# Conv input weights: the low parts built by a negated copy and an accumulating DMA instead of a Vector subtraction, with fewer convolution taps on TensorE

A Trainium2 kernel in raw Bass, reviewed for correctness before it was run.

## The reference

~~~python
import math
import jax, jax.numpy as jnp
from jax import lax
import numpy as np
D_MODEL = 1024
BATCH = 1
SEQ = 512
DEPTH = 4
CHUNK = 64
N_META = 16
N_MIXERS = 3
N_POOL_LAYERS = (DEPTH + 2) // 3
N_DIFF_LAYERS = (DEPTH + 1) // 3
N_CONV_LAYERS = DEPTH // 3
POOL_WINDOWS = (2, 4, 8, 16)
POOL_GROUP = D_MODEL // len(POOL_WINDOWS)
DA_HEADS = 8
DA_HEAD_DIM = D_MODEL // (2 * DA_HEADS)
Q_BLOCK = 128
REL_BUCKETS = 32
REL_MAX_DIST = 128
CONV_WIDTH = 31
FFN_HIDDEN = ((8 * D_MODEL + 3 * 256 - 1) // (3 * 256)) * 256
RMS_EPS = 1e-6
LN_EPS = 1e-5
SUBLN_EPS = 1e-5
kernel_name = 'hybrid_pool_diffattn_conformer_trunk'
def rmsnorm(x, g, eps=RMS_EPS):
    xf = x.astype(jnp.float32)
    y = xf * lax.rsqrt(jnp.mean(xf * xf, axis=-1, keepdims=True) + eps)
    return (y * g.astype(jnp.float32)).astype(x.dtype)
def layernorm(x, g, b, eps=LN_EPS):
    xf = x.astype(jnp.float32)
    mu = jnp.mean(xf, axis=-1, keepdims=True)
    var = jnp.mean(jnp.square(xf - mu), axis=-1, keepdims=True)
    y = (xf - mu) * lax.rsqrt(var + eps)
    return (y * g.astype(jnp.float32) + b.astype(jnp.float32)).astype(x.dtype)
def chunk_id(pos):
    return jnp.where(pos < N_META, 0, 1 + (pos - N_META) // CHUNK)
def t5_bucket(rel):
    half = REL_BUCKETS // 2
    max_exact = half // 2
    offset = jnp.where(rel > 0, half, 0)
    n = jnp.abs(rel)
    log_ratio = jnp.log(jnp.maximum(n, 1).astype(jnp.float32) / max_exact) / math.log(REL_MAX_DIST / max_exact)
    large = jnp.minimum(max_exact + (log_ratio * (half - max_exact)).astype(jnp.int32), half - 1)
    return offset + jnp.where(n < max_exact, n, large)
def trailing_mean(xg, win):
    L = xg.shape[1]
    cs0 = jnp.pad(jnp.cumsum(xg.astype(jnp.float32), axis=1), ((0, 0), (1, 0), (0, 0)))
    lagged = jnp.pad(cs0, ((0, 0), (win, 0), (0, 0)))[:, 1:L + 1]
    count = jnp.minimum(jnp.arange(1, L + 1), win).astype(jnp.float32)[None, :, None]
    return (cs0[:, 1:] - lagged) / count
def pool_mixer(h, w, b, scale):
    B_, L, _ = h.shape
    groups = []
    for g, win in enumerate(POOL_WINDOWS):
        hg = h[..., g * POOL_GROUP:(g + 1) * POOL_GROUP]
        groups.append(trailing_mean(hg, win).astype(h.dtype) - hg)
    pooled = jnp.stack(groups, axis=2)
    mixed = jnp.einsum('blgc,gcd->blgd', pooled, w).reshape(B_, L, D_MODEL)
    return (mixed + b) * scale
def diff_attention(h, w_qkv, w_o, lq1, lk1, lq2, lk2, subln_g, rel_bias_table, lam_init):
    B_, L, _ = h.shape
    q, k, v = jnp.split(h @ w_qkv, 3, axis=-1)
    Lp = -(-L // Q_BLOCK) * Q_BLOCK
    pad = ((0, 0), (0, Lp - L), (0, 0))
    q = jnp.pad(q, pad).reshape(B_, Lp, DA_HEADS, 2, DA_HEAD_DIM)
    k = jnp.pad(k, pad).reshape(B_, Lp, DA_HEADS, 2, DA_HEAD_DIM)
    v = jnp.pad(v, pad).reshape(B_, Lp, DA_HEADS, 2 * DA_HEAD_DIM)
    f32 = jnp.float32
    lam = (jnp.exp(jnp.sum(lq1.astype(f32) * lk1.astype(f32)))
           - jnp.exp(jnp.sum(lq2.astype(f32) * lk2.astype(f32))) + lam_init)
    key_pos = jnp.arange(Lp, dtype=jnp.int32)
    key_chunk = chunk_id(key_pos)
    n_blk = Lp // Q_BLOCK
    qb = q.reshape(B_, n_blk, Q_BLOCK, DA_HEADS, 2, DA_HEAD_DIM).transpose(1, 0, 2, 3, 4, 5)
    scale = DA_HEAD_DIM ** -0.5
    def one_block(args):
        qi, blk = args
        q_pos = blk * Q_BLOCK + jnp.arange(Q_BLOCK, dtype=jnp.int32)
        s = jnp.einsum('bqhcd,bkhcd->bhcqk', qi, k).astype(f32) * scale
        bias = rel_bias_table.astype(f32)[t5_bucket(key_pos[None, :] - q_pos[:, None])]
        s = s + bias.transpose(2, 0, 1)[None, :, None]
        mask = key_chunk[None, :] <= chunk_id(q_pos)[:, None]
        p = jax.nn.softmax(jnp.where(mask, s, -jnp.inf), axis=-1)
        wts = p[:, :, 0] - lam * p[:, :, 1]
        return jnp.einsum('bhqk,bkhe->bqhe', wts.astype(v.dtype), v)
    o = lax.map(one_block, (qb, jnp.arange(n_blk, dtype=jnp.int32)))
    o = o.transpose(1, 0, 2, 3, 4).reshape(B_, Lp, DA_HEADS, 2 * DA_HEAD_DIM)[:, :L]
    o = rmsnorm(o, subln_g, SUBLN_EPS) * (1.0 - lam_init)
    return o.reshape(B_, L, D_MODEL) @ w_o
def conformer_conv(h, w_in, b_in, dw_w, dw_b, ln_g, ln_b, w_out, b_out):
    a, gate = jnp.split(h @ w_in + b_in, 2, axis=-1)
    u = a * jax.nn.sigmoid(gate)
    u = jnp.pad(u, ((0, 0), (CONV_WIDTH - 1, 0), (0, 0)))
    u = lax.conv_general_dilated(u, dw_w[:, None, :], window_strides=(1,), padding='VALID',
                                 dimension_numbers=('NWC', 'WIO', 'NWC'),
                                 feature_group_count=D_MODEL) + dw_b
    u = jax.nn.silu(layernorm(u, ln_g, ln_b))
    return u @ w_out + b_out
def swiglu_ffn(h, w_gate, w_up, w_down):
    return (jax.nn.silu(h @ w_gate) * (h @ w_up)) @ w_down
def _normal(k, shape, scale):
    return jax.random.normal(k, shape, jnp.float32) * scale
def setup_inputs(seed: int = 0) -> dict:
    key = jax.random.key(seed)
    ks = jax.random.split(key, 32)
    D, F = D_MODEL, FFN_HIDDEN
    return {
        'x': _normal(ks[0], (BATCH, SEQ, D), 1.0),
        'meta_tokens': _normal(ks[1], (N_META, D), 1.0),
        'norm_mix_g': 1.0 + _normal(ks[2], (DEPTH, D), 0.05),
        'norm_ffn_g': 1.0 + _normal(ks[3], (DEPTH, D), 0.05),
        'final_norm_g': 1.0 + _normal(ks[4], (D,), 0.05),
        'rel_bias_table': _normal(ks[5], (REL_BUCKETS, DA_HEADS), 0.5),
        'pool_w': _normal(ks[6], (N_POOL_LAYERS, len(POOL_WINDOWS), POOL_GROUP, POOL_GROUP), POOL_GROUP ** -0.5),
        'pool_b': _normal(ks[7], (N_POOL_LAYERS, D), 0.02),
        'pool_scale': 0.5 + _normal(ks[8], (N_POOL_LAYERS, D), 0.05),
        'attn_w_qkv': _normal(ks[9], (N_DIFF_LAYERS, D, 3 * D), D ** -0.5),
        'attn_w_o': _normal(ks[10], (N_DIFF_LAYERS, D, D), D ** -0.5),
        'attn_lambda_q1': _normal(ks[11], (N_DIFF_LAYERS, DA_HEAD_DIM), 0.1),
        'attn_lambda_k1': _normal(ks[12], (N_DIFF_LAYERS, DA_HEAD_DIM), 0.1),
        'attn_lambda_q2': _normal(ks[13], (N_DIFF_LAYERS, DA_HEAD_DIM), 0.1),
        'attn_lambda_k2': _normal(ks[14], (N_DIFF_LAYERS, DA_HEAD_DIM), 0.1),
        'attn_subln_g': 1.0 + _normal(ks[15], (N_DIFF_LAYERS, 2 * DA_HEAD_DIM), 0.05),
        'conv_w_in': _normal(ks[16], (N_CONV_LAYERS, D, 2 * D), D ** -0.5),
        'conv_b_in': _normal(ks[17], (N_CONV_LAYERS, 2 * D), 0.02),
        'conv_dw_w': _normal(ks[18], (N_CONV_LAYERS, CONV_WIDTH, D), CONV_WIDTH ** -0.5),
        'conv_dw_b': _normal(ks[19], (N_CONV_LAYERS, D), 0.02),
        'conv_ln_g': 1.0 + _normal(ks[20], (N_CONV_LAYERS, D), 0.05),
        'conv_ln_b': _normal(ks[21], (N_CONV_LAYERS, D), 0.02),
        'conv_w_out': _normal(ks[22], (N_CONV_LAYERS, D, D), D ** -0.5),
        'conv_b_out': _normal(ks[23], (N_CONV_LAYERS, D), 0.02),
        'ffn_w_gate': _normal(ks[24], (DEPTH, D, F), D ** -0.5),
        'ffn_w_up': _normal(ks[25], (DEPTH, D, F), D ** -0.5),
        'ffn_w_down': _normal(ks[26], (DEPTH, F, D), F ** -0.5),
    }
def reference(x, meta_tokens, norm_mix_g, norm_ffn_g, final_norm_g, rel_bias_table,
              pool_w, pool_b, pool_scale,
              attn_w_qkv, attn_w_o, attn_lambda_q1, attn_lambda_k1, attn_lambda_q2, attn_lambda_k2, attn_subln_g,
              conv_w_in, conv_b_in, conv_dw_w, conv_dw_b, conv_ln_g, conv_ln_b, conv_w_out, conv_b_out,
              ffn_w_gate, ffn_w_up, ffn_w_down):
    B_ = x.shape[0]
    meta = jnp.broadcast_to(meta_tokens[None].astype(x.dtype), (B_, N_META, D_MODEL))
    h = jnp.concatenate([meta, x], axis=1)
    for i in range(DEPTH):
        mixer, j = i % N_MIXERS, i // N_MIXERS
        y = rmsnorm(h, norm_mix_g[i])
        if mixer == 0:
            y = pool_mixer(y, pool_w[j], pool_b[j], pool_scale[j])
        elif mixer == 1:
            lam_init = 0.8 - 0.6 * math.exp(-0.3 * i)
            y = diff_attention(y, attn_w_qkv[j], attn_w_o[j], attn_lambda_q1[j], attn_lambda_k1[j],
                               attn_lambda_q2[j], attn_lambda_k2[j], attn_subln_g[j], rel_bias_table, lam_init)
        else:
            y = conformer_conv(y, conv_w_in[j], conv_b_in[j], conv_dw_w[j], conv_dw_b[j],
                               conv_ln_g[j], conv_ln_b[j], conv_w_out[j], conv_b_out[j])
        h = h + y
        h = h + swiglu_ffn(rmsnorm(h, norm_ffn_g[i]), ffn_w_gate[i], ffn_w_up[i], ffn_w_down[i])
    return rmsnorm(h[:, N_META:], final_norm_g)
_drawn_inputs = setup_inputs
def setup_inputs(seed=0):
    import zlib
    import numpy as np
    out = dict(_drawn_inputs(seed))
    spreads = {}
    factors = {'conv_b_in': 6.062, 'conv_dw_b': 3.624, 'conv_ln_b': 6.416, 'conv_b_out': 4.35}
    for name, (base, spread) in spreads.items():
        noise = np.random.default_rng([zlib.crc32(name.encode()), seed]).standard_normal(out[name].shape)
        drawn = base * np.exp(spread * noise) if base else spread * noise
        out[name] = __import__('jax').numpy.asarray(drawn.astype(out[name].dtype))
    for name, factor in factors.items():
        out[name] = (out[name] * factor).astype(out[name].dtype)
    return out
~~~

## The kernel before

This version passed the check below.

Parts that the change does not touch are left out, as marked.

~~~python
import math
from contextlib import ExitStack
import numpy as np
import concourse.bass as bass
from concourse import mybir
F32 = mybir.dt.float32
F32R = mybir.dt.float32r
I32 = mybir.dt.int32
ALU = mybir.AluOpType
ACT = mybir.ActivationFunctionType
ds = bass.ds
P = 128
D = 1024
SEQ = 512
META = 16
TOK = META + SEQ
HALF = TOK // 2
NB = D // P
PAIRS = NB // 2
NF = 2816 // P
HEADS = 8
HEAD_DIM = 64
BUCKETS = 32
MAX_DIST = 128
CHUNK = 64
TAPS = 31
TENSOR_TAPS = 13
LAST_TAPS = 15
UPAD = TAPS - 1
WINDOWS = (2, 4, 8, 16)
EDGE = max(WINDOWS)
CUT = 2 * P
OVER = CUT - EDGE + 1
TILES = 5
LAST = 32
TILE_STARTS = (0, P, OVER, OVER + P, TOK - LAST)
TILE_ROWS = (P, P, P, TOK - LAST - OVER - P, LAST)
WIDE = TOK - CUT
BAND0 = TILE_STARTS[-1] - CUT
BAND_N = P + EDGE
FIRST0 = BAND0 + CUT - OVER + WIDE
LOW0 = FIRST0 + CUT
BANDS = LOW0 + EDGE
QT = SEQ // P
RMS_EPS, LN_EPS, SUBLN_EPS = 1e-6, 1e-5, 1e-5
LAM_INIT = 0.8 - 0.6 * math.exp(-0.3 * 1)
SLOT = 1024
SLOTS = 4
HEAD_F = 4
MID_PARTS = 3
LAST_PAIRS = 3
FFN_PAIRS = 2 * MID_PARTS + LAST_PAIRS
LAST_F = 2 * LAST_PAIRS
PRODUCTS = 7
SUB = SLOT // 2
(B11, B21, B22, T3, T1, T4, T2) = range(PRODUCTS)
SPILL = 512 - HALF - META
MASKED = -1e30
LOWEST = -3e38
RSQRT_SEED = 0x5F3759DF
CUBIC = math.sqrt(0.375)
LATE_HEADS = 2
LN_SINGLE = 4
LN_SUMS = tuple(range(LN_SINGLE)) + tuple(range(LN_SINGLE, NB, 2))
REL0 = -(TOK - 1)
REL_N = P - REL0
REL_PITCH = 656
# ... lines 68 to 70 left out
ROWS = 50
(R_POOL0, R_FFN0, R_ATTN, R_FFN1, R_CONV, R_LN, R_FFN2, R_POOL3, R_FFN3) = range(9)
SUMS_OF_ROWS = (R_POOL0,)
SUMS_OF_PAIRS = (R_LN,)
SUMS_OF_SQUARES = (R_FFN0, R_FFN2, R_FFN3)
(H_IN, H_POOL0, H_FFN0, H_ATTN, H_FFN1, H_CONV, H_FFN2, H_POOL3) = range(8)
(Y_POOL0, Y_FFN0, Y_ATTN, Y_FFN1, Y_CONV, Y_FFN2, Y_POOL3, Y_FFN3) = range(8)
SPREADS = (R_FFN0, R_ATTN, R_FFN1, R_CONV, R_LN, R_FFN2, R_FFN3)
# ... lines 79 to 126 left out
class Memory:
    def __init__(self, nc, ctx):
# ... lines 129 to 131 left out
        ctx.enter_context(nc.sbuf_tensor("arena", [P, words], F32))
# ... lines 133 to 246 left out
        self.out_squares = new("out_squares", [P, D])
class Semaphores:
    def __init__(self, sem):
        self.vec_in = sem("vec_in")
        self.lam_in = sem("lam_in")
        self.table_in = sem("table_in")
        self.rel_once_out = sem("rel_once_out")
        self.rel_out = sem("rel_out")
        self.bias_in = sem("bias_in")
        self.gain_in = sem("gain_in")
        self.out_done = sem("out_done")
        self.vec_zeroed = sem("vec_zeroed")
        self.vec_ready = sem("vec_ready")
        self.consts_ready = sem("consts_ready")
        self.rel_ready = sem("rel_ready")
        self.rows_turned = sem("rows_turned")
        self.turned_read = sem("turned_read")
        self.lam_sums = sem("lam_sums")
        self.lam_exps = sem("lam_exps")
        self.hi_ready = sem("hi_ready")
        self.lo_ready = sem("lo_ready")
        self.tile_used = sem("tile_used")
        self.h_ready = sem("h_ready")
        self.sumsq_ready = sem("sumsq_ready")
        self.token_sums = sem("token_sums")
        self.diag_ready = sem("diag_ready")
        self.rstd_sums = sem("rstd_sums")
        self.rstd_ready = sem("rstd_ready")
        self.y_hi_ready = sem("y_hi_ready")
        self.y_ready = sem("y_ready")
        self.gate_ready = sem("gate_ready")
        self.pairs_read = sem("pairs_read")
        self.silu_ready = sem("silu_ready")
        self.hid_ready = sem("hid_ready")
        self.hid_hi_ready = sem("hid_hi_ready")
        self.hidden_ready = sem("hidden_ready")
        self.tok_cleared = sem("tok_cleared")
        self.band_built = sem("band_built")
        self.band_hi_ready = sem("band_hi_ready")
        self.band_ready = sem("band_ready")
        self.bands_out = sem("bands_out")
        self.bands_in = sem("bands_in")
        self.tok_ready = sem("tok_ready")
# ... lines 290 to 379 left out
def trunk(nc, a, out):
# ... lines 381 to 383 left out
    with ctx:
        m = Memory(nc, ctx)
        s = Semaphores(lambda name: ctx.enter_context(nc.semaphore(name)))
        x_in = [ctx.enter_context(nc.semaphore(f"x_in{i}")) for i in range(TILES)]
        raw_in = [ctx.enter_context(nc.semaphore(f"raw_in{i}")) for i in range(SLOTS)]
        ps = ctx.enter_context(nc.psum_tensor("ps", [P, 8, 512], F32))
        rel_once = nc.dram_tensor("rel_once", [HEADS, REL_PITCH], F32, kind="Internal").ap()
        bands_dram = nc.dram_tensor("bands_scratch", [P, 4, BANDS], F32, kind="Internal").ap()
        rel_dram = nc.dram_tensor("rel_scratch", [HEADS, P, REL_PITCH], F32, kind="Internal").ap()
        def vec_col(row, block):
            return m.vec[:, ds(block * ROWS + row, 1)]
        def blk(t, d, t0=0, n=TOK):
            return t[:, ds(d * TOK + t0, n)]
        def halves(ap, half=HALF):
# ... lines 398 to 423 left out
        def _(sp):
# ... lines 425 to 440 left out
            def load(off, i, per, src, at_col, width):
                slot = off % SLOTS
                sp.dma_start(m.w_raw[:, slot, at_col:at_col + width].rearrange("p (k c) -> p k c", k=src.shape[1]),
                             src).then_inc(raw_in[slot], 16)
            def free(off, i, per):
                if off >= SLOTS:
# ... lines 447 to 468 left out
            def load_ffn(layer):
                wg, wu, wd = (a[name][layer] for name in ("ffn_w_gate", "ffn_w_up", "ffn_w_down"))
                part0, down0 = first[f"part{layer}"], first[f"down{layer}"]
                def load_product_pair(i, q):
                    f0 = HEAD_F + 2 * q
                    for slot, (w, f) in enumerate(((wg, f0 + 1), (wg, f0), (wu, f0 + 1), (wu, f0))):
                        if q in (0, 2 * MID_PARTS):
                            sp.wait_ge(s.lo_ready, i * 4 + (part0 + 2 * q + slot + 1))
                        else:
                            sp.wait_ge(s.op_lo, i * 12 + 3 * (2 * pair_of(layer, q) - 1 + slot // 2))
                        load(slot, 0, 4, columns(w, 0, D, i * (4 * P) + f * P), 0, SLOT)
                def load_part(i, j):
# ... lines 481 to 534 left out
        def _(pool):
# ... lines 536 to 618 left out
                        pool.tensor_scalar(t, t, 1.0, 1.875, ALU.mult, ALU.add)
                    else:
                        pool.tensor_scalar(t, t, -0.5, 1.5, ALU.mult, ALU.add)
                    pool.drain()
                    pool.tensor_tensor(r, t, r, ALU.mult)
                    pool.drain()
                for j in range(QT):
                    pool.tensor_scalar(m.o_diag[:, j * P:(j + 1) * P], m.ident[:, :], m.o_r[:, j:j + 1], None, ALU.mult)
                pool.tensor_scalar(m.o_diag[0:META, QT * P:TOK], m.ident[0:META, 0:META], m.o_r[0:META, QT:QT + 1],
                                   None, ALU.mult).then_inc(s.o_diagonal, 1)
            with pool.Fori(1, HEADS - LATE_HEADS + 1) as hd:
                pool.wait_ge(s.scores_read, hd * 5)
                pool.tensor_copy(m.bias_cur[:, :], m.bias[:, ds(hd * TOK, TOK)]).then_inc(s.bias_cur_ready, 1)
                row_factors(hd - 1)
            for hd in range(HEADS - LATE_HEADS + 1, HEADS):
                pool.wait_ge(s.scores_read, hd * 5)
                pool.tensor_copy(m.bias_cur[:, :], m.bias[:, hd * TOK:(hd + 1) * TOK]).then_inc(s.bias_cur_ready, 1)
            sum_squares(R_FFN1, H_ATTN)
            sum_squares(R_CONV, H_FFN1)
            pool.memset(m.cv_sum[:, :], 0.0)
            pool.drain()
            with pool.Fori(0, NB - 1) as d:
                pool.wait_ge(s.cv_ready, d + 1)
                pool.tensor_tensor(m.cv_sum[:, :], m.cv_sum[:, :], blk(m.cv, d), ALU.add).then_inc(s.cv_summed, 1)
                pool.drain()
            sum_squares(R_FFN2, H_CONV)
            pool.wait_ge(s.bands_out, 16)
            pool.wait_ge(s.tile_used, first["down2"] + 1)
            pool.dma_start(m.bands[:, :, :], bands_dram).then_inc(s.bands_in, 16)
            sum_squares(R_POOL3, H_FFN2)
            pool.wait_ge(s.tok_ready, 2)
            for d in range(NB):
                pool.wait_ge(s.y_ready, NB * Y_POOL3 + d + 1)
                pool.tensor_tensor(blk(m.h, d), blk(m.h, d), m.pool_bs[:, 1, d:d + 1].to_broadcast([P, TOK]), ALU.add)\
                    .then_inc(s.h_biased, 1)
            sum_squares(R_FFN3, H_POOL3)
        @block.tensor
        def _(pe):
            def chunk(bank, half, slot, col, x_hi, x_lo, begin, end):
                for w, xs in ((m.w_hi, (x_hi, x_lo)), (m.w_lo, (x_hi,))):
                    for n, x in enumerate(xs):
                        for hf in range(1 if half == SEQ else 2):
                            mm = pe.matmul(ps[:, bank + hf, 0:half], w[:, slot, col:col + P], x(hf),
                                           start=begin and w is m.w_hi and n == 0, stop=end and w is m.w_lo)
                return mm
            def operand(t, k, t0, half):
# ... lines 665 to 690 left out
            def pool_layer(name, which, r, yn, hn):
                t0 = first[name]
                def rows_times_weights(i):
# ... lines 694 to 699 left out
                    for g in range(4):
                        if i == 0:
                            pe.wait_ge(s.lo_ready, t0 + g + 1)
                            pe.wait_ge(s.y_ready, NB * yn + 2 * g + 2)
                        out = ps[0:rows, base + g // 2, (g % 2) * 256:(g % 2 + 1) * 256]
# ... lines 705 to 756 left out
            def pair_layer(name, n, e0, r, yn, hn, t0, half, conv=False, pooled=None):
                tile0 = first[name]
                def head_by_blocks():
                    if pooled is None:
                        pe.wait_ge(s.h_ready, NB * hn + 4)
                    else:
                        for d in range(3):
                            windows(d, pooled, hn)
                    pe.wait_ge(s.lo_ready, tile0 + 2)
                    for k in range(NB):
                        pe.wait_ge(s.y_ready, NB * yn + k + 1)
# ... lines 768 to 775 left out
                def pairs(i, head, pars=range(2)):
                    for par in pars:
# ... lines 778 to 784 left out
                        for c in range(2):
                            t = tile0 + 2 * par + c
                            if conv and c == 1 and not head:
                                pe.wait_ge(s.cv_ready, i * 2 + (par - 1))
                            if head and par == 1 and c == 1:
                                if len(pars) == 1:
                                    spread_rstd(r)
                                pe.wait_ge(s.rstd_ready, r + 1)
                            pe.wait_ge(s.lo_ready, i * 4 + (t + 1))
                            for k in range(NB):
                                if head and par == 0 and c == 0:
# ... lines 796 to 814 left out
                if conv:
                    convolve(n - 1, 1)
            def out_layer(name, hn, x_hi, x_lo, split, per_round, ready, ready0, entry, t0=0, half=HALF):
                tile0 = first[name]
                per = per_round * len(split)
# ... lines 820 to 1164 left out
            def attention_end():
# ... lines 1166 to 1171 left out
                for g in range(2):
                    attn_out(g, HEADS - 2)
                pe.wait_ge(s.lo_ready, first["attn_out"] + 3)
                attn_out(2, 0)
                attn_out(2, 1)
# ... lines 1177 to 1214 left out
            def fill(n):
                for _ in range(n):
                    pe.matmul(ps[:, 0, 0:HALF], m.y_hi[:, 0:P], m.y_hi[:, 0:HALF], start=True, stop=True)
            pe.wait_ge(s.cv_summed, NB - 1)
            for hf in range(2):
                pe.matmul(ps[:, 4 + hf, 0:HALF], m.ones[:, :], m.cv_sum[:, hf * HALF:(hf + 1) * HALF],
                          start=True, stop=False)
            pe.wait_ge(s.cv_ready, NB)
            for hf in range(2):
                mm = pe.matmul(ps[:, 4 + hf, 0:HALF], m.ones[:, :], blk(m.cv, NB - 1, hf * HALF, HALF),
# ... lines 1225 to 1234 left out
            ffn(3, R_FFN3, Y_FFN3, H_POOL3, META, SEQ, pooled=1)
        def ahead(name, n_groups, per_group, rounds):
            t0 = first[name]
            def tiles_of(last, g):
                shift = (rounds - 1) * (n_groups // rounds) * per_group if last else 0
                base = t0 + 2 + g * per_group
                return [(base + c, cols[base + c + shift] if base + c + shift < tiles else 0)
                        for c in range(per_group)]
            return tiles_of
        @block.scalar
        def _(act):
            def split_hi(t, i, per, n):
                if n == 0:
                    return
                slot = t % SLOTS
                act.wait_ge(raw_in[slot], (i * (per // SLOTS) + (t // SLOTS + 1 + pairs_done(first, t))) * 16)
                if t >= SLOTS:
                    act.wait_ge(s.tile_used, i * per + (t - SLOTS + 1))
                act.activation(m.w_hi[:, slot, 0:n], m.w_raw[:, slot, 0:n], ACT.Copy).then_inc(s.hi_ready, 1)
            def y_hi(d, hn, yn, row, t0, n):
                act.wait_ge(s.h_ready, d + (NB * hn + 1))
                act.activation(blk(m.y_hi, d, t0, n), blk(m.h, d, t0, n), ACT.Copy, scale=vec_col(row, d))\
                   .then_inc(s.y_hi_ready, 1)
            def squares(ready, ready0, src, square):
                for d in range(NB):
                    act.wait_ge(ready, ready0 + d + 1)
                    act.activation(blk(square, d), blk(src, d), ACT.Square).then_inc(s.square_ready, 1)
            def rounds(name, groups, per_group, n_rounds, epilogue, peel=False, early=0):
                tiles_of = ahead(name, groups, per_group, n_rounds)
                per_round = groups // n_rounds
                def one(i, last, ahead=0):
                    for g in range(per_round):
                        for t, n in tiles_of(last, g):
                            if not (last and g < early):
                                split_hi(t + ahead, i, per_round * per_group, n)
                        epilogue(i * per_round + g)
                if peel:
                    one(0, False, early)
                if int(peel) < n_rounds - 1:
                    with act.Fori(int(peel), n_rounds - 1) as i:
                        one(i, False)
                one(n_rounds - 1, True)
            def pool_layer(name, which, r, y_in, hn, yn, row):
                tile0 = first[name]
                for c in (2, 3):
                    split_hi(tile0 + c, 0, 0, cols[tile0 + c])
                if name == "pool0":
                    act.wait_ge(s.vec_ready, 1)
                    for d in range(NB):
                        y_hi(d, H_IN, Y_POOL0, ROW_MIX + 0, 0, TOK)
                    act.wait_ge(s.band_built, 1)
                    act.activation(m.bands[:, :, 0:LOW0], m.bands_raw[:, :, :], ACT.Copy).then_inc(s.band_hi_ready, 1)
                else:
                    act.wait_ge(s.token_sums, r + 1)
                act.wait_ge(s.vec_bias_ready, 1)
                def add_bias(d):
                    act.wait_ge(s.y_ready, NB * y_in + d + 1)
# ... lines 1292 to 1297 left out
                for i in range(TILES):
# ... lines 1299 to 1303 left out
                    act.activation(m.z_hi[0:n, i, :].rearrange("p (b n) -> p b n", b=2), ps[0:n, base:base + 2, :],
                                   ACT.Copy, scale=m.tok_r[0:n, i:i + 1]).then_inc(s.z_hi_ready, 1)
                    if i < TILES - 1 and name == "pool0":
                        add_bias(2 * i)
# ... lines 1308 to 1310 left out
                for d in range(NB):
                    y_hi(d, hn, yn, row, 0, TOK)
                    act.activation(blk(m.x_square, d), blk(m.h, d), ACT.Square).then_inc(s.square_ready, 1)
                if name == "pool0":
                    act.wait_ge(s.rel_ready, 1)
                    act.dma_start(rel_once, m.rel[:, :]).then_inc(s.rel_once_out, 16)
            def ffn(layer, hn, yn, row, t0=0, n=TOK):
                f0, hw = HEAD_F * layer, n // 2
                part0, down0 = first[f"part{layer}"], first[f"down{layer}"]
                def factor_hi(dst, src):
                    act.activation(dst, src, ACT.Copy).then_inc(s.t_hi_ready, 1)
                def pair(f):
                    if f == 2:
# ... lines 1324 to 1328 left out
                    act.wait_ge(s.hid_ready, f + (f0 + 1))
                    act.activation(blk(m.hid_hi, f, t0, n), m.hid[:, 0:n], ACT.Copy).then_inc(s.hid_hi_ready, 1)
                def operands_hi(i, q, kind, step, j=None):
                    mat = matrix_of(layer, q, kind)
                    hi = ring[kind][0]
                    if step == 1:
                        for slot in ((0, 1) if kind == "gate" else (2, 3)):
                            act.wait_ge(raw_in[slot], i * 48 + raw_count(layer, q))
                        if j is not None:
                            act.wait_ge(s.tile_used, i * 4 + (part0 + 4 * j + 2))
# ... lines 1339 to 1352 left out
                    n_sub = 3 if step == 1 else 2
                    act.activation(hi[:, sub * SUB:(sub + n_sub) * SUB], src, ACT.Copy).then_inc(s.op_hi, 1)
                def tile_hi(i, j, c):
                    act.wait_ge(raw_in[c], i * 48 + (part0 // 4 + j + 1 + pair_of(layer, 2 * j)) * 16)
                    act.wait_ge(s.products, i * 28 + (14 * pair_of(layer, 2 * j) - 7))
                    act.activation(m.w_hi[:, c, :], m.w_raw[:, c, :], ACT.Copy).then_inc(s.hi_ready, 1)
                def unit(i, q, kind, begin, between, second, third):
                    begin()
                    act.wait_ge(s.products, i * 28 + (PRODUCTS * matrix_of(layer, q, kind) + 1))
                    bank, dst = (0, m.sumsq[:, 0:hw]) if kind == "gate" else (1, m.sumsq[:, HALF:HALF + hw])
                    act.activation(dst, ps[:, bank, 0:hw], ACT.Copy).then_inc(s.snaps, 1)
                    between()
                    second()
# ... lines 1366 to 1369 left out
                def mixed_hi(i, q, b):
                    act.wait_ge(s.hid_mixed, i * 2 + (pair_of(layer, q) + 1))
                    act.activation(hid_pair(m.hid_hi, b, t0, hw), four(m.up4, hw), ACT.Copy).then_inc(s.mixed_hi, 1)
                def nothing():
                    pass
# ... lines 1375 to 1410 left out
                if layer == 3:
                    act.wait_ge(s.products, 2 * PRODUCTS * pair_of(layer, FFN_PAIRS))
                    for c in range(SLOTS, LAST_F):
                        t = down0 + c
                        act.wait_ge(raw_in[t % SLOTS], (t // SLOTS + 1 + pairs_done(first, t)) * 16)
                        act.activation(m.y_hi[:, (c - SLOTS) * SLOT:(c - SLOTS + 1) * SLOT], m.w_raw[:, t % SLOTS, :], ACT.Copy)\
                            .then_inc(s.hi_ready, 1)
# ... lines 1418 to 1439 left out
            def copy_rows(h):
# ... lines 1441 to 1443 left out
                act.activation(m.o_raw[:, META:], ps[:, 4, 0:SEQ], ACT.Copy)
                act.activation(m.o_raw[:, 0:META], ps[:, 5, 0:META], ACT.Copy).then_inc(s.o_copied, 1)
                act.wait_ge(s.o_copied, h + 1)
                act.activation(m.o_sq[:, :], m.o_raw[:, :], ACT.Square).then_inc(s.o_squares, 1)
            def o_hi(h):
                act.wait_ge(s.o_normed, h + 1)
                act.activation(blk(m.o_hi, h), m.o_raw[:, :], ACT.Copy).then_inc(s.o_hi_ready, 1)
            def attention_step(h, proj, mid, old):
                h1, h2 = h - 1, h - 2
# ... lines 1453 to 1465 left out
                if mid:
                    act.wait_ge(s.turned, turn_number(h, "v") + 1)
                    act.activation(m.v_hi[:, 1:, :], ps[:, 7, :].rearrange("p (j e) -> p j e", j=QT), ACT.Copy)
                    act.activation(m.v_hi[0:META, 0, :], ps[0:META, 6, 0:P], ACT.Copy).then_inc(s.turned_hi, 1)
                if proj:
                    split_hi(t0 + 3, h, 4, 512)
# ... lines 1472 to 1485 left out
                if proj:
                    wait(act, s.scores_done, h * 5)
                    for c, (hi, x) in enumerate(((m.q_hi, m.q), (m.k_hi, m.k))):
                        act.wait_ge(s.qkv_read, h * 3 + (c + 1))
                        act.activation(hi[:, :], x[:, :], ACT.Copy).then_inc(s.qk_hi_ready, 1)
                if mid:
                    weights_hi(h, "w2", 2, 2)
# ... lines 1493 to 1517 left out
            attention_step(HEADS + 1, False, False, True)
            rounds("attn_out", NB, 1, 2, lambda d: y_hi(d, H_ATTN, Y_FFN1, ROW_FFN + 1, 0, TOK), True, 2)
            ffn(1, H_FFN1, Y_CONV, ROW_MIX + 2)
            def conv_gate(c):
                par = conv_parity[0] % 2
                conv_parity[0] += 1
                wait(act, s.conv_done, c - 1)
                for tap in range(tensor_taps(c)):
                    for dst, w in ((m.tap_hi, m.vec_hi), (m.tap_lo, m.vec_lo)):
                        e = act.activation(dst[:, par, tap, :], m.ident[:, :], ACT.Copy,
                                           scale=w[:, ds(c * ROWS + (ROW_DW + tap), 1)].bitcast(F32))
                e.then_inc(s.taps_ready, 1)
                act.wait_ge(s.pairs_read, c + (2 * HEAD_F + 1))
                act.activation(m.cv_sig[:, :], m.cv_gate[:, :], ACT.Sigmoid, bias=vec_col(ROW_CONV_IN + 1, c))\
                   .then_inc(s.sig_ready, 1)
                act.wait_ge(s.u_ready, c + 1)
                act.activation(m.u_hi[:, par, :], m.cv_u[:, :], ACT.Copy).then_inc(s.u_hi_ready, 1)
            conv_parity = [0]
            act.wait_ge(s.tile_used, first["conv_in"])
            act.activation(m.vec_hi[:, :], m.vec[:, :], ACT.Copy).then_inc(s.vec_hi_ready, 1)
            act.wait_ge(s.vec_lo_ready, 1)
            rounds("conv_in", NB, 2, NB // 2, conv_gate, True)
            for g in (2, 3):
                split_hi(first["conv_out"] + g, 0, 0, SLOT)
            squares(s.cv_centred, 0, m.cv, m.cv_square)
            for c in range(NB):
                act.wait_ge(s.cv_scaled, c + 1)
                act.activation(blk(m.cv, c), blk(m.cv, c), ACT.Silu, scale=vec_col(ROW_LNG, c),
                               bias=vec_col(ROW_LNB, c)).then_inc(s.cv_silu_ready, 1)
                act.wait_ge(s.cv_silu_ready, c + 1)
                act.activation(blk(m.cv_hi, c), blk(m.cv, c), ACT.Copy).then_inc(s.cv_hi_ready, 1)
            def conv_out(d):
                y_hi(d, H_CONV, Y_FFN2, ROW_FFN + 2, 0, TOK)
                act.activation(blk(m.cv_square, d), blk(m.h, d), ACT.Square).then_inc(s.square_ready, 1)
            rounds("conv_out", NB, 1, 2, conv_out, True, 2)
            ffn(2, H_FFN2, Y_POOL3, ROW_MIX + 3)
            pool_layer("pool3", 1, R_POOL3, Y_POOL3, H_POOL3, Y_FFN3, ROW_FFN + 3)
            ffn(3, None, None, None, META, SEQ)
            for i in range(QT):
                for b in range(2):
                    act.wait_ge(s.rows_done, 2 * i + b + 1)
                    act.activation(m.out_squares[:, b * SEQ:(b + 1) * SEQ], ps[:, 2 * i + b, :], ACT.Square,
                                   accum_out=m.row_parts[:, 2 * i + b:2 * i + b + 1]).then_inc(s.row_summed, 1)
# ... lines 1561 to 1565 left out
        def _(dve):
            def split_lo(t, i, per, n):
# ... lines 1568 to 1571 left out
                dve.tensor_tensor(m.w_lo[:, slot, 0:n], m.w_raw[:, slot, 0:n],
                                  m.w_hi[:, slot, 0:n].bitcast(F32), ALU.subtract).then_inc(s.lo_ready, 1)
            def y_lo(d, yn, row, t0, n):
                dve.wait_ge(s.y_hi_ready, d + (NB * yn + 1))
# ... lines 1576 to 1604 left out
                    sums = m.tok_x[:, 0:n]
                    dve.tensor_reduce(out=sums, in_=ps[:, 7, 0:n * len(LN_SUMS)].rearrange("p (n j) -> p n j", j=len(LN_SUMS)),
                                      axis=mybir.AxisListType.X, op=ALU.add)
                    dve.drain()
                e = dve.tensor_scalar(m.tok_x[:, 0:n], sums, 1.0 / D, eps, ALU.mult, ALU.add)
                if not spread:
                    e.then_inc(s.rstd_ready, 1)
                rsqrt(m.tok_x[:, 0:n], m.tok_r[:, 0:n], n)
                if not spread:
                    dve.engine_nop().then_inc(s.tok_ready, 1)
                    return
                for i in range(QT):
                    dve.tensor_scalar(m.square[:, i * P:(i + 1) * P], m.ident[:, :], m.tok_r[:, i:i + 1], None,
                                      ALU.mult)
                dve.tensor_scalar(m.square[:, QT * P:TOK], m.ident[:, P - META:P], m.tok_r[:, QT:QT + 1], None,
                                  ALU.mult).then_inc(s.diag_ready, 1)
                if before_copy:
                    before_copy()
                dve.wait_ge(s.rstd_sums, spreads(r) + 1)
                dve.tensor_copy(halves(m.rstd[:, :]), banks(6, HALF)).then_inc(s.rstd_ready, 1)
                dve.drain()
            def rounds(name, groups, per_group, n_rounds, epilogue, before=None, early=0, first_part=None):
                tiles_of = ahead(name, groups, per_group, n_rounds)
                per_round = groups // n_rounds
                def one(i, last, head=False):
                    for g in range(per_round):
                        if first_part and early:
                            first_part(i * per_round + g)
                        for t, n in tiles_of(last, g):
                            if not (last and g < early):
                                split_lo(t + (early if head else 0), i, per_round * per_group, n)
                        if first_part and not early:
                            first_part(i * per_round + g)
                        if head and g == 0 and before:
                            before()
                        epilogue(i * per_round + g)
                begin = 0
                if before or early:
                    one(0, False, True)
                    begin = 1
                if begin < n_rounds - 1:
                    with dve.Fori(begin, n_rounds - 1) as i:
                        one(i, False)
                one(n_rounds - 1, True)
            def pool_layer(name, which, r, yn, hn, row):
                tile0 = first[name]
                def add_windows(d):
                    base = 4 + 2 * (d % 2)
                    dve.wait_ge(s.h_biased, NB * which + d + 1)
                    dve.wait_ge(s.pooled, NB * which + d + 1)
                    means = ps[:, base:base + 2, :].rearrange("p b n -> p (b n)")[:, CUT:CUT + TOK]
                    dve.scalar_tensor_tensor(out=blk(m.h, d), in0=means, scalar=vec_col(ROW_POOL_S + which, d),
                                             in1=blk(m.h, d), op0=ALU.mult, op1=ALU.add).then_inc(s.h_ready, 1)
                for c in (2, 3):
                    split_lo(tile0 + c, 0, 0, cols[tile0 + c])
# ... lines 1660 to 1689 left out
                y_lo(NB - 1, yn, row, 0, TOK)
            def out_rounds(name, per_group, n_rounds, half, t0, bank_bias, yn, row, sets=(0, 4), early=0):
                def add(d):
                    t = first[name]
                    dve.wait_ge(s.tile_used, d * per_group + (t + per_group))
                    base = sets[parity[0] % len(sets)]
                    parity[0] += 1
# ... lines 1697 to 1708 left out
            def ffn(layer, r, yn, row, t0=0, half=HALF):
# ... lines 1710 to 1756 left out
                def first_sum(i, q, kind):
                    for slot in ((0, 1) if kind == "gate" else (2, 3)):
                        dve.wait_ge(raw_in[slot], i * 48 + raw_count(layer, q))
                    dve.tensor_tensor(raw_of(kind, 0, 1), raw_of(kind, 0, 1), raw_of(kind, 1, 2), ALU.add)
                def operands_lo(i, q, kind, step):
# ... lines 1762 to 1922 left out
            def weights_lo(h, what, j0, j1):
# ... lines 1924 to 1932 left out
                dve.tensor_tensor(m.wtm_lo[:, j0:last, :],
                                  ps[0:META, 6, 0:(last - j0) * P].rearrange("p (j e) -> p j e", e=P),
                                  m.wtm_hi[:, j0:last, :].bitcast(F32), ALU.subtract).then_inc(s.turned_lo, 1)
            def guess_factors(h, step):
                dve.wait_ge(s.turned, turn_number(step, "sums") + 1)
# ... lines 1938 to 1957 left out
            def o_lo(h):
                dve.wait_ge(s.o_hi_ready, h + 1)
                dve.tensor_tensor(blk(m.o_lo, h), m.o_raw[:, :], blk(m.o_hi, h).bitcast(F32), ALU.subtract)\
                   .then_inc(s.o_lo_ready, 1)
            def read_projection(h, par, c, x, scale):
                dve.wait_ge(s.tile_used, h * 4 + (first["attn"] + (1, 2, 4)[c]))
                dve.scalar_tensor_tensor(out=halves(x[:, :]), in0=banks(proj_banks(par, c), HALF), scalar=scale,
# ... lines 1965 to 2066 left out
            def add_products(c, par):
                dve.wait_ge(s.conv_done, c + 1)
                dve.tensor_tensor(halves(blk(m.cv, c)), banks(4 * par + 2, HALF), halves(blk(m.cv, c)), ALU.add)\
                   .then_inc(s.cv_ready, 1)
            def conv_block(c):
                par = conv_parity[0] % 2
                base = 4 * par
                conv_parity[0] += 1
                r2 = halves(m.rstd[:, :])
                dve.wait_ge(s.tile_used, c * 2 + (first["conv_in"] + 2))
                dve.tensor_tensor(halves(m.cv_gate[:, :]), banks(base + 2, HALF), r2, ALU.mult)\
                   .then_inc(s.pairs_read, 1)
# ... lines 2079 to 2086 left out
                    u = m.cv_u[:, tap:tap + TOK]
                    if n == 0:
                        dve.tensor_scalar(sums[0], u, vec_col(ROW_DW + tap, c), vec_col(ROW_DWB, c), ALU.mult, ALU.add)
                    elif n == 1:
                        dve.tensor_scalar(sums[1], u, vec_col(ROW_DW + tap, c), None, ALU.mult)
                    else:
                        if n % 2 == 0:
                            dve.drain()
                        dve.scalar_tensor_tensor(out=sums[n % 2], in0=u, scalar=vec_col(ROW_DW + tap, c),
                                                 in1=sums[n % 2], op0=ALU.mult, op1=ALU.add)
                    if n == 3:
                        dve.wait_ge(s.u_hi_ready, c + 1)
                        dve.tensor_tensor(m.u_lo[:, par, :], m.cv_u[:, :], m.u_hi[:, par, :].bitcast(F32),
                                          ALU.subtract).then_inc(s.u_lo_ready, 1)
                    if n == 9 and not (isinstance(c, int) and c == 0):
                        add_products(c - 1, 1 - par)
                dve.drain()
                dve.tensor_tensor(sums[0], sums[0], sums[1], ALU.add)
            def conv_start():
                dve.memset(m.cv_u[:, 0:UPAD], 0.0)
                rstd_of(R_CONV, RMS_EPS)
            rounds("conv_in", NB, 2, NB // 2, conv_block, conv_start)
            dve.drain()
            add_products(NB - 1, 1)
            split_lo(first["conv_out"] + 2, 0, 0, SLOT)
            dve.wait_ge(s.cv_sums, 1)
            dve.tensor_scalar(halves(m.cv_mean[:, :]), banks(4, HALF), 1.0 / D, None, ALU.mult)
            dve.drain()
            for c in range(NB):
                dve.tensor_tensor(blk(m.cv, c), blk(m.cv, c), m.cv_mean[:, :], ALU.subtract)\
                   .then_inc(s.cv_centred, 1)
            for d in range(LN_SINGLE, NB, 2):
                add_squares(R_LN, d // 2, m.cv_square)
            rstd_of(R_LN, LN_EPS, before_copy=lambda: split_lo(first["conv_out"] + 3, 0, 0, SLOT))
            def cv_lo(c):
                dve.wait_ge(s.cv_hi_ready, c + 1)
                dve.tensor_tensor(blk(m.cv_lo, c), blk(m.cv, c), blk(m.cv_hi, c).bitcast(F32), ALU.subtract)\
                   .then_inc(s.cv_lo_ready, 1)
            for c in range(NB):
                dve.tensor_tensor(blk(m.cv, c), blk(m.cv, c), m.rstd[:, :], ALU.mult).then_inc(s.cv_scaled, 1)
                if c >= 2:
                    cv_lo(c - 2)
            for c in (NB - 2, NB - 1):
                cv_lo(c)
            out_rounds("conv_out", 1, 2, HALF, 0, ROW_CONV_OUT, Y_FFN2, ROW_FFN + 2, (0, 2, 4, 6), 2)
            ffn(2, R_FFN2, Y_POOL3, ROW_MIX + 3)
# ... lines 2133 to 2149 left out
INPUTS = """x meta_tokens norm_mix_g norm_ffn_g final_norm_g rel_bias_table pool_w pool_b pool_scale
# ... lines 2151 to 2153 left out
def kernel(**inputs):
# ... lines 2155 to 2158 left out
    for name in INPUTS:
        arrays[f"in_{name}"] = np.ascontiguousarray(inputs[name])
        a[name] = nc.dram_tensor(f"in_{name}", arrays[f"in_{name}"].shape, F32, kind="ExternalInput").ap()
    out = nc.dram_tensor("out_rows_dram", (1, SEQ, D), F32, kind="ExternalOutput").ap()
# ... lines 2163 to 2166 left out
~~~

## The change

The conv_in layer splits every weight tile into a rounded high part and a low remainder, and the Vector engine has been doing the subtraction. Here ScalarE writes the negated rounded weight into `w_lo`, and a DMA from the Pool queue adds `w_raw` onto it, which leaves the remainder without a Vector instruction. Pool then publishes the tile on `lo_ready` in place of the Vector engine. The Vector time that this frees takes over two more depthwise taps in each block but the last, so `TENSOR_TAPS` falls from 13 to 11.

~~~diff
--- before.py
+++ after.py
@@ -23,9 +23,9 @@
 BUCKETS = 32
 MAX_DIST = 128
 CHUNK = 64
 TAPS = 31
-TENSOR_TAPS = 13
+TENSOR_TAPS = 11
 LAST_TAPS = 15
 UPAD = TAPS - 1
 WINDOWS = (2, 4, 8, 16)
 EDGE = max(WINDOWS)
@@ -264,8 +264,10 @@
         self.lam_sums = sem("lam_sums")
         self.lam_exps = sem("lam_exps")
         self.hi_ready = sem("hi_ready")
         self.lo_ready = sem("lo_ready")
+        self.negated = sem("negated")
+        self.lo_added = sem("lo_added")
         self.tile_used = sem("tile_used")
         self.h_ready = sem("h_ready")
         self.sumsq_ready = sem("sumsq_ready")
         self.token_sums = sem("token_sums")
@@ -636,12 +638,27 @@
             sum_squares(R_FFN1, H_ATTN)
             sum_squares(R_CONV, H_FFN1)
             pool.memset(m.cv_sum[:, :], 0.0)
             pool.drain()
-            with pool.Fori(0, NB - 1) as d:
-                pool.wait_ge(s.cv_ready, d + 1)
-                pool.tensor_tensor(m.cv_sum[:, :], m.cv_sum[:, :], blk(m.cv, d), ALU.add).then_inc(s.cv_summed, 1)
-                pool.drain()
+            def add_raw(c):
+                for n in range(2):
+                    slot = (first["conv_in"] + 2 + n) % SLOTS if c % 2 == 0 else (first["conv_in"] + n) % SLOTS
+                    pool.wait_ge(s.negated, 2 * c + n + 1)
+                    pool.dma_start(m.w_lo[:, slot, :], m.w_raw[:, slot, :], accum_op=ALU.add).then_inc(s.lo_added, 16)
+                for n in range(2):
+                    pool.wait_ge(s.lo_added, 16 * (2 * c + n + 1))
+                    pool.drain().then_inc(s.lo_ready, 1)
+            pool.wait_ge(s.lo_ready, first["conv_in"] + 2)
+            for c in range(NB):
+                add_raw(c)
+                if c > 1:
+                    pool.wait_ge(s.cv_ready, c - 1)
+                    pool.tensor_tensor(m.cv_sum[:, :], m.cv_sum[:, :], blk(m.cv, c - 2), ALU.add)\
+                        .then_inc(s.cv_summed, 1)
+                    pool.drain()
+            pool.wait_ge(s.cv_ready, NB - 1)
+            pool.tensor_tensor(m.cv_sum[:, :], m.cv_sum[:, :], blk(m.cv, NB - 2), ALU.add).then_inc(s.cv_summed, 1)
+            pool.drain()
             sum_squares(R_FFN2, H_CONV)
             pool.wait_ge(s.bands_out, 16)
             pool.wait_ge(s.tile_used, first["down2"] + 1)
             pool.dma_start(m.bands[:, :, :], bands_dram).then_inc(s.bands_in, 16)
@@ -1258,16 +1275,21 @@
             def squares(ready, ready0, src, square):
                 for d in range(NB):
                     act.wait_ge(ready, ready0 + d + 1)
                     act.activation(blk(square, d), blk(src, d), ACT.Square).then_inc(s.square_ready, 1)
-            def rounds(name, groups, per_group, n_rounds, epilogue, peel=False, early=0):
+            def negative_hi(t):
+                act.activation(m.w_lo[:, t % SLOTS, :], m.w_raw[:, t % SLOTS, :], ACT.Copy, scale=-1.0)\
+                   .then_inc(s.negated, 1)
+            def rounds(name, groups, per_group, n_rounds, epilogue, peel=False, early=0, negate=False):
                 tiles_of = ahead(name, groups, per_group, n_rounds)
                 per_round = groups // n_rounds
                 def one(i, last, ahead=0):
                     for g in range(per_round):
                         for t, n in tiles_of(last, g):
                             if not (last and g < early):
                                 split_hi(t + ahead, i, per_round * per_group, n)
+                                if negate:
+                                    negative_hi(t)
                         epilogue(i * per_round + g)
                 if peel:
                     one(0, False, early)
                 if int(peel) < n_rounds - 1:
@@ -1535,9 +1557,9 @@
             conv_parity = [0]
             act.wait_ge(s.tile_used, first["conv_in"])
             act.activation(m.vec_hi[:, :], m.vec[:, :], ACT.Copy).then_inc(s.vec_hi_ready, 1)
             act.wait_ge(s.vec_lo_ready, 1)
-            rounds("conv_in", NB, 2, NB // 2, conv_gate, True)
+            rounds("conv_in", NB, 2, NB // 2, conv_gate, True, negate=True)
             for g in (2, 3):
                 split_hi(first["conv_out"] + g, 0, 0, SLOT)
             squares(s.cv_centred, 0, m.cv, m.cv_square)
             for c in range(NB):
@@ -1622,17 +1644,18 @@
                     before_copy()
                 dve.wait_ge(s.rstd_sums, spreads(r) + 1)
                 dve.tensor_copy(halves(m.rstd[:, :]), banks(6, HALF)).then_inc(s.rstd_ready, 1)
                 dve.drain()
-            def rounds(name, groups, per_group, n_rounds, epilogue, before=None, early=0, first_part=None):
+            def rounds(name, groups, per_group, n_rounds, epilogue, before=None, early=0, first_part=None,
+                       split=True):
                 tiles_of = ahead(name, groups, per_group, n_rounds)
                 per_round = groups // n_rounds
                 def one(i, last, head=False):
                     for g in range(per_round):
                         if first_part and early:
                             first_part(i * per_round + g)
                         for t, n in tiles_of(last, g):
-                            if not (last and g < early):
+                            if split and not (last and g < early):
                                 split_lo(t + (early if head else 0), i, per_round * per_group, n)
                         if first_part and not early:
                             first_part(i * per_round + g)
                         if head and g == 0 and before:
@@ -2104,11 +2127,12 @@
                 dve.tensor_tensor(sums[0], sums[0], sums[1], ALU.add)
             def conv_start():
                 dve.memset(m.cv_u[:, 0:UPAD], 0.0)
                 rstd_of(R_CONV, RMS_EPS)
-            rounds("conv_in", NB, 2, NB // 2, conv_block, conv_start)
+            rounds("conv_in", NB, 2, NB // 2, conv_block, conv_start, split=False)
             dve.drain()
             add_products(NB - 1, 1)
+            dve.wait_ge(s.lo_ready, first["conv_out"] + 2)
             split_lo(first["conv_out"] + 2, 0, 0, SLOT)
             dve.wait_ge(s.cv_sums, 1)
             dve.tensor_scalar(halves(m.cv_mean[:, :]), banks(4, HALF), 1.0 / D, None, ALU.mult)
             dve.drain()
~~~

## The check

The check is the build for the chip, then a run in the instruction-level simulator with its race detector on. The run must end, and the outputs must be finite and agree with the reference within bounds. The ways it can end:

A. it passes
B. a data race: two accesses to the same memory (SBUF, PSUM or DRAM) that nothing orders, a PSUM bank conflict among them
C. a semaphore race: a wait that different increments can meet, or an increment or clear that is not ordered with a wait and can change what the wait sees
D. deadlock or hang: instructions wait on each other for ever, whether the build finds the cycle, the simulator stops, or the run times out
E. NaN or inf turns up in an output or on the way
F. wrong values: finite, but they differ from the reference by more than the check allows
G. a read of memory that was never written or still holds another tile's data, or an access out of bounds
H. the build refuses the kernel: no space, an operand or instruction that the hardware rules do not allow, or a check of the builder such as low-precision accumulation
I. the chip stops the program with an error

## The review, before the run

**Tile counts.** `rounds("conv_in", NB, 2, NB // 2, ...)` walks 8 groups of 2 tiles, from `first["conv_in"] + 2` to `+ 17`. The last two are conv_out's first two tiles. ScalarE therefore raises `negated` 16 times. Pool's `add_raw(c)` for c = 0..7 waits for 2c+1 and 2c+2, also 16 values. Slots agree: group c holds tile `t0+2+2c+n`, which is `(t0+2+n) % 4` for even c and `(t0+n) % 4` for odd c.

**`lo_ready` changes owner.** Pool first waits `lo_ready >= first["conv_in"] + 2`, so every earlier Vector increment is in. Pool adds 16, reaching `first["conv_out"] + 2`. The Vector engine waits for that value before its next `split_lo`. The two writers are ordered.

**`w_lo` and `w_hi` reuse.** `negative_hi` follows `split_hi` on the same engine, behind the `raw_in` and `tile_used` waits, so PE has finished with the slot. `negated` comes after the `w_hi` write, so a PE wait on `lo_ready` should still cover `w_hi`, provided `lo_ready` is sound.

**`lo_added`.** This deserves the least trust. `add_raw` issues two DMAs back to back, both with `.then_inc(s.lo_added, 16)`. Only then does it run `pool.wait_ge(s.lo_added, 16 * (2 * c + n + 1))` for n = 0 and n = 1.

- For c = 0 both DMAs are in flight when Pool waits for 16, and up to 32 increments can arrive.
- The Trainium skill's page "DMA: Bandwidth & Descriptors" says a DMA's 16 is a sum of +1s from engines that finish independently. Two DMAs in flight on one semaphore can therefore fill an intermediate threshold between them. For example, 12 from the first and 4 from the second make 16.
- One Pool queue does not repair this, because nothing orders different SDMA engines.
- The first `pool.wait_ge` can then pass while its tile's accumulation has not landed.
- PE reads that `w_lo` slot behind `lo_ready`, which Pool raises after this wait and the drain.
- The second wait, 32, is sound because it needs every increment so far. Group c+1 is issued only after it, so each of the eight trips has exactly one ambiguous wait, at 16(2c+1).
- The older code keeps `raw_in[slot]` and `x_in{i}` as one semaphore per transfer slot, which avoids this pattern.

**Deadlock.** Pool's wait `cv_ready >= c - 1` needs `add_products(c-2)`, which runs in `conv_block(c-1)`. That block's tiles come from `add_raw(c-2)`, already done. PE's group c+1 needs `add_raw(c)`, which precedes the wait. No cycle appears.

**cv_sum.** The loop adds blocks 0..5 and the tail adds block 6. That is seven `cv_summed` increments against `pe.wait_ge(s.cv_summed, NB - 1)`, with a drain between additions. Safe.

**Taps.** 31 - 11 = 20 Vector taps, so n = 3 and n = 9 still occur and the even-n drains still separate the partial sums. `LAST_TAPS` stays 15, above the new count.

**Numerics.** Rounding is symmetric in sign, so -hi + raw is the old remainder.

**Legality.** Accumulating DMA is allowed only from Pool, and Pool issues it. `w_lo` appears to be float32r, so the DMA may combine a cast with the accumulation. The existing `m.bands` load from Pool looks like such a cast without accumulation. Refusal of the combination is the second risk.

**Vector schedule.** `split=False` skips only `split_lo`. `before` and the epilogue still run.

Chances: A 0.18, B 0.06, C 0.58, D 0.03, E 0.01, F 0.03, G 0.01, H 0.09, I 0.01.

Forecast: C

## The result

The version failed with a semaphore race.

~~~text
SemaphoreRace: Pool (I-1300) waits for semaphore $119 lo_added >= 16, which can be met by Pool (I-1296) (incremented it to 16) and also by Pool (I-1298) (incremented it to 32): on hardware the wait may pass after either.
~~~

## The repair

A later version passed the same check. Against the failing version:

~~~diff
--- before.py
+++ after.py
@@ -260,19 +260,19 @@
         self.consts_ready = sem("consts_ready")
         self.rel_ready = sem("rel_ready")
         self.rows_turned = sem("rows_turned")
         self.turned_read = sem("turned_read")
         self.lam_sums = sem("lam_sums")
         self.lam_exps = sem("lam_exps")
         self.hi_ready = sem("hi_ready")
         self.lo_ready = sem("lo_ready")
         self.negated = sem("negated")
-        self.lo_added = sem("lo_added")
+        self.lo_added = [sem(f"lo_added{n}") for n in range(2)]
         self.tile_used = sem("tile_used")
         self.h_ready = sem("h_ready")
         self.sumsq_ready = sem("sumsq_ready")
         self.token_sums = sem("token_sums")
         self.diag_ready = sem("diag_ready")
         self.rstd_sums = sem("rstd_sums")
         self.rstd_ready = sem("rstd_ready")
         self.y_hi_ready = sem("y_hi_ready")
         self.y_ready = sem("y_ready")
@@ -637,21 +637,21 @@
                 pool.tensor_copy(m.bias_cur[:, :], m.bias[:, hd * TOK:(hd + 1) * TOK]).then_inc(s.bias_cur_ready, 1)
             sum_squares(R_FFN1, H_ATTN)
             sum_squares(R_CONV, H_FFN1)
             pool.memset(m.cv_sum[:, :], 0.0)
             pool.drain()
             def add_raw(c):
                 for n in range(2):
                     slot = (first["conv_in"] + 2 + n) % SLOTS if c % 2 == 0 else (first["conv_in"] + n) % SLOTS
                     pool.wait_ge(s.negated, 2 * c + n + 1)
-                    pool.dma_start(m.w_lo[:, slot, :], m.w_raw[:, slot, :], accum_op=ALU.add).then_inc(s.lo_added, 16)
+                    pool.dma_start(m.w_lo[:, slot, :], m.w_raw[:, slot, :], accum_op=ALU.add).then_inc(s.lo_added[n], 16)
                 for n in range(2):
-                    pool.wait_ge(s.lo_added, 16 * (2 * c + n + 1))
+                    pool.wait_ge(s.lo_added[n], 16 * (c + 1))
                     pool.drain().then_inc(s.lo_ready, 1)
             pool.wait_ge(s.lo_ready, first["conv_in"] + 2)
             for c in range(NB):
                 add_raw(c)
                 if c > 1:
                     pool.wait_ge(s.cv_ready, c - 1)
                     pool.tensor_tensor(m.cv_sum[:, :], m.cv_sum[:, :], blk(m.cv, c - 2), ALU.add)\
                         .then_inc(s.cv_summed, 1)
                     pool.drain()
~~~

## Why

**The lines.** `add_raw(c)` issues two accumulating DMAs before it waits for either, and both raise one semaphore: `pool.dma_start(m.w_lo[:, slot, :], m.w_raw[:, slot, :], accum_op=ALU.add).then_inc(s.lo_added, 16)`. A second loop then runs `pool.wait_ge(s.lo_added, 16 * (2 * c + n + 1))`, followed by `pool.drain().then_inc(s.lo_ready, 1)`.

**The arithmetic.** For c = 0 the two DMAs can take `lo_added` from 0 to 32, and the waits ask for 16 (n = 0) and 32 (n = 1). The threshold 16 arises only for c = 0 and n = 0, so I-1300 is that wait. The message gives I-1296 the step to 16 and I-1298 the step to 32, so these are the two DMAs of that call, n = 0 and n = 1.

The wait for 16 is meant to say that the first tile's DMA is complete. Nothing orders the increments of one SDMA engine against those of another. A count of 16 can therefore be made up of some increments from each DMA, before the first DMA has finished. The checker refuses a wait that either increment can meet.

The wait for 32 is sound, because it needs every increment issued so far. `add_raw(c + 1)` is called after that wait, so no third DMA on the semaphore is in flight. The pattern comes back on each of the eight calls, at the threshold 16(2c + 1). The tool named only the first.

**What hangs on the wait.** **What follows the wait.** After it and the `pool.drain()` behind it, Pool raises `lo_ready`, the semaphore on which PE waits before it uses a weight tile.

**The repair.** The line `self.lo_added = [sem(f"lo_added{n}") for n in range(2)]` gives each of the two positions its own semaphore. The DMA raises `s.lo_added[n]`, and the wait becomes `pool.wait_ge(s.lo_added[n], 16 * (c + 1))`. On semaphore n at most one DMA is now in flight: the next one on it belongs to call c + 1, after both waits of call c. A value of 16(c + 1) needs all the increments of c + 1 DMAs, and exactly c + 1 have been issued. The threshold changes because each semaphore now receives 16 per call instead of 32.

This cures the fault and does not only quiet the check: a wait can now be met only by the DMA it names. The two DMAs can still overlap. The repair has no other lines.

**What the repaired run closes.** Everything else in the change stayed as it was and passed: the accumulating DMA into `w_lo`, the negated copy, Pool's 16 increments of `lo_ready`, the reordered `cv_sum` loop and `TENSOR_TAPS = 11`. None of these caused the failure.

**What is not settled.** No run shows in which order the two DMAs would in fact have finished, or what the output would have been after an early pass. Waiting for each DMA before issuing the next on the same semaphore should also remove the ambiguity, at the price of the overlap (not run).

## On a chip

On a chip the first wait could pass before its tile's addition has landed. This rests on the Trainium skill's page "DMA: Bandwidth & Descriptors", which says that increments of two DMAs in flight on one semaphore can fill a threshold between them and reports stale data seen on trn2 from this pattern; this kernel was not run on a chip.

## The review in hindsight

The review named the cause and chose the right letter. The deciding step was to write out the order inside `add_raw`: "For c = 0 both DMAs are in flight when Pool waits for 16, and up to 32 increments can arrive." It then separated the ambiguous wait at 16 from the sound one at 32 and generalised to 16(2c+1). The tool reported that first wait, with the same two values.

It put "Refusal of the combination" of cast and accumulation second among the risks, at 0.09. The repaired version keeps the same accumulating DMA and passed, so the builder takes it.

The ambiguous wait alone is the fault.

## What to carry to other kernels

When a change moves work onto DMAs, list for each completion semaphore how many DMAs can be in flight when each wait executes. If a second one may already be issued without a wait for the first before it, a wait for the first one's total is ambiguous, even when both come from one queue in program order. On a semaphore shared by DMAs in flight together, check that a wait for any of them asks for the sum of all increments so far, all of theirs included, whichever engine issues them. Otherwise give each in-flight position its own semaphore and recompute the thresholds per semaphore, as the passing version does, and check that no position is issued again before its wait has passed.
